# Second modulation product: six of its weight chunks summed on the Vector engine, with the buffers, semaphores and PE schedule that go with it

A Trainium2 kernel in raw Bass, reviewed for correctness before it was run.

## The reference

~~~python
import jax, jax.numpy as jnp
from jax import lax
import numpy as np
D_MODEL = 1024
BATCH = 1
SEQ = 128
DEPTH = 1
DEC_BATCH = 1
DEC_SEQ = 512
PAST_LEN = 128
GRID_W = 64
N_HEADS_M = 8
HEAD_DIM_M = 128
D_MLSTM = N_HEADS_M * HEAD_DIM_M
CHUNK = 64
POOL_WINDOWS = (2, 4, 8, 16)
N_POOL_GROUPS = 4
POOL_GROUP_DIM = 128
D_POOL = N_POOL_GROUPS * POOL_GROUP_DIM
N_EXPERT_GROUPS = 4
EXPERTS_PER_GROUP = 4
N_EXPERTS = N_EXPERT_GROUPS * EXPERTS_PER_GROUP
D_EXPERT = 512
TOP_K_IN_GROUP = 2
IN_SPLITS = (D_MLSTM, D_MLSTM, D_MLSTM, D_MLSTM, 4 * N_HEADS_M, D_POOL, D_MODEL, D_MODEL)
D_IN = 4 * D_MLSTM + 4 * N_HEADS_M + D_POOL + 2 * D_MODEL
GATE_OFFSET = 4 * D_MLSTM
EPS = 1e-6
NEG = -1e30
kernel_name = "hybrid_mlstm_pool_hiermoe_diffusion_step"
def _rmsnorm(x, g):
    xf = x.astype(jnp.float32)
    y = xf * lax.rsqrt(jnp.mean(xf * xf, axis=-1, keepdims=True) + EPS) * g.astype(jnp.float32)
    return y.astype(x.dtype)
def _mlstm_scan(q, k, v, log_i, log_f, C0, n0, m0):
    B, H, T, Dh = q.shape
    nc = T // CHUNK
    def to_chunks(a):
        return jnp.moveaxis(a.reshape(a.shape[:2] + (nc, CHUNK) + a.shape[3:]), 2, 0)
    xs = (to_chunks(q), to_chunks(k), to_chunks(v), to_chunks(log_i), to_chunks(log_f))
    lower = jnp.tril(jnp.ones((CHUNK, CHUNK), dtype=bool))
    def step(carry, inp):
        C, n, m = carry
        qc, kc, vc, ic, fc = inp
        b = jnp.cumsum(fc, axis=-1)
        dmat = jnp.where(lower, b[..., :, None] - b[..., None, :] + ic[..., None, :], NEG)
        inter = b + m[..., None]
        m_t = jnp.maximum(inter, jnp.max(dmat, axis=-1))
        w_intra = jnp.exp(dmat - m_t[..., None])
        w_inter = jnp.exp(inter - m_t)
        s = jnp.einsum('bhtd,bhsd->bhts', qc, kc) * w_intra
        num = w_inter[..., None] * jnp.einsum('bhtd,bhde->bhte', qc, C) + jnp.einsum('bhts,bhse->bhte', s, vc)
        den = w_inter * jnp.einsum('bhtd,bhd->bht', qc, n) + jnp.sum(s, axis=-1)
        h = num / jnp.maximum(jnp.abs(den), jnp.exp(-m_t))[..., None]
        b_last = b[..., -1]
        m_new = m_t[..., -1]
        w_state = jnp.exp(b_last[..., None] - b + ic - m_new[..., None])
        decay = jnp.exp(b_last + m - m_new)
        C_new = decay[..., None, None] * C + jnp.einsum('bhs,bhsd,bhse->bhde', w_state, kc, vc)
        n_new = decay[..., None] * n + jnp.einsum('bhs,bhsd->bhd', w_state, kc)
        return (C_new, n_new, m_new), h
    (C, n, m), hs = lax.scan(step, (C0, n0, m0), xs)
    h = jnp.moveaxis(hs, 0, 2).reshape(B, H, T, Dh)
    return h, C, n, m
def _mlstm_branch(q_raw, k_raw, v_raw, o_raw, gates, gn_gain, C0, n0, m0):
    B, T, _ = q_raw.shape
    def heads(a):
        return a.reshape(B, T, N_HEADS_M, HEAD_DIM_M).transpose(0, 2, 1, 3).astype(jnp.float32)
    q = heads(q_raw)
    k = heads(k_raw) * (HEAD_DIM_M ** -0.5)
    v = heads(v_raw)
    g = gates.astype(jnp.float32).transpose(0, 2, 1)
    i_f, f_f, i_b, f_b = jnp.split(g, 4, axis=1)
    C0 = C0.astype(jnp.float32); n0 = n0.astype(jnp.float32); m0 = m0.astype(jnp.float32)
    h_f, C_f, n_f, m_f = _mlstm_scan(q, k, v, i_f, jax.nn.log_sigmoid(f_f), C0[:, 0], n0[:, 0], m0[:, 0])
    def flip(a):
        return jnp.flip(a, axis=2)
    h_b, C_b, n_b, m_b = _mlstm_scan(flip(q), flip(k), flip(v), flip(i_b), flip(jax.nn.log_sigmoid(f_b)),
                                     C0[:, 1], n0[:, 1], m0[:, 1])
    h = h_f + flip(h_b)
    h = h * lax.rsqrt(jnp.mean(h * h, axis=-1, keepdims=True) + EPS)
    h = h.transpose(0, 2, 1, 3).reshape(B, T, D_MLSTM) * gn_gain.astype(jnp.float32)
    y = (h * jax.nn.sigmoid(o_raw.astype(jnp.float32))).astype(q_raw.dtype)
    C = jnp.stack([C_f, C_b], axis=1)
    n = jnp.stack([n_f, n_b], axis=1)
    m = jnp.stack([m_f, m_b], axis=1)
    return y, C, n, m
def _window_bounds(size, w):
    idx = jnp.arange(size)
    lo = jnp.clip(idx - w // 2, 0, size)
    hi = jnp.clip(idx - w // 2 + w, 0, size)
    return lo, hi
def _pool_1d(u, w):
    T = u.shape[1]
    cs = jnp.pad(jnp.cumsum(u, axis=1), ((0, 0), (1, 0), (0, 0)))
    lo, hi = _window_bounds(T, w)
    s = jnp.take(cs, hi, axis=1) - jnp.take(cs, lo, axis=1)
    return s / (hi - lo).astype(jnp.float32)[None, :, None]
def _pool_2d(g, w):
    R, W = g.shape[1], g.shape[2]
    integ = jnp.pad(jnp.cumsum(jnp.cumsum(g, axis=1), axis=2), ((0, 0), (1, 0), (1, 0), (0, 0)))
    rl, rh = _window_bounds(R, w)
    cl, ch = _window_bounds(W, w)
    def corner(ri, ci):
        return jnp.take(jnp.take(integ, ri, axis=1), ci, axis=2)
    s = corner(rh, ch) - corner(rl, ch) - corner(rh, cl) + corner(rl, cl)
    cnt = ((rh - rl)[:, None] * (ch - cl)[None, :]).astype(jnp.float32)
    return s / cnt[None, :, :, None]
def _pool_branch(u, w_pool_grp, pool_scale, rows):
    B, T, _ = u.shape
    uf = u.astype(jnp.float32)
    outs = []
    for gi, w in enumerate(POOL_WINDOWS):
        ug = uf[..., gi * POOL_GROUP_DIM:(gi + 1) * POOL_GROUP_DIM]
        if rows is None:
            pooled = _pool_1d(ug, w)
        else:
            pooled = _pool_2d(ug.reshape(B, rows, GRID_W, POOL_GROUP_DIM), w).reshape(B, T, POOL_GROUP_DIM)
        outs.append(pooled - ug)
    p = jnp.stack(outs, axis=2).astype(u.dtype)
    y = jnp.einsum('btgc,gcd->btgd', p, w_pool_grp).reshape(B, T, D_POOL)
    return y * pool_scale
def _hier_moe(h, w_router_grp, b_router_grp, w_router_exp, b_router_exp, w_exp_gate, w_exp_up, w_exp_down):
    B, T, D = h.shape
    ht = h.reshape(B * T, D)
    hf = ht.astype(jnp.float32)
    lg = hf @ w_router_grp.astype(jnp.float32) + b_router_grp.astype(jnp.float32)
    pg = jax.nn.softmax(lg, axis=-1)
    grp_oh = jax.nn.one_hot(jnp.argmax(lg, axis=-1), N_EXPERT_GROUPS, dtype=jnp.float32)
    p_top = jnp.sum(pg * grp_oh, axis=-1, keepdims=True)
    le = jnp.einsum('nd,dge->nge', hf, w_router_exp.astype(jnp.float32)) + b_router_exp.astype(jnp.float32)
    le_sel = jnp.einsum('nge,ng->ne', le, grp_oh)
    top_v, top_i = lax.top_k(le_sel, TOP_K_IN_GROUP)
    w2 = jax.nn.softmax(top_v, axis=-1) * p_top
    w_in_grp = jnp.sum(jax.nn.one_hot(top_i, EXPERTS_PER_GROUP, dtype=jnp.float32) * w2[..., None], axis=1)
    w_dense = (grp_oh[:, :, None] * w_in_grp[:, None, :]).reshape(B * T, N_EXPERTS)
    a = jnp.einsum('nd,edf->nef', ht, w_exp_gate)
    u = jnp.einsum('nd,edf->nef', ht, w_exp_up)
    act = jax.nn.silu(a) * u * w_dense.astype(ht.dtype)[..., None]
    out = jnp.einsum('nef,efd->nd', act, w_exp_down)
    return out.reshape(B, T, D)
def _layer(x, mod, C0, n0, m0, rows, g_norm1, w_in, b_in, gn_gain, w_pool_grp, pool_scale,
           w_proj_a, w_proj_b, w_out, g_norm2, w_router_grp, b_router_grp, w_router_exp,
           b_router_exp, w_exp_gate, w_exp_up, w_exp_down):
    shift1, scale1, gate1, shift2, scale2, gate2 = [m[:, None, :] for m in jnp.split(mod, 6, axis=-1)]
    h = _rmsnorm(x, g_norm1) * (1 + scale1) + shift1
    proj = h @ w_in + b_in
    split_at = [int(s) for s in np.cumsum(IN_SPLITS)[:-1]]
    q_raw, k_raw, v_raw, o_raw, gates, u_pool, g_a, g_b = jnp.split(proj, split_at, axis=-1)
    y_a, C, n, m = _mlstm_branch(q_raw, k_raw, v_raw, o_raw, gates, gn_gain, C0, n0, m0)
    y_b = _pool_branch(u_pool, w_pool_grp, pool_scale, rows)
    merged = jax.nn.sigmoid(g_a) * (y_a @ w_proj_a) + jax.nn.sigmoid(g_b) * (y_b @ w_proj_b)
    x = x + gate1 * (merged @ w_out)
    h2 = _rmsnorm(x, g_norm2) * (1 + scale2) + shift2
    x = x + gate2 * _hier_moe(h2, w_router_grp, b_router_grp, w_router_exp, b_router_exp,
                              w_exp_gate, w_exp_up, w_exp_down)
    return x, C, n, m
def setup_inputs(seed: int = 0) -> dict:
    key = jax.random.key(seed)
    ks = jax.random.split(key, 32)
    f32 = jnp.float32
    def nrm(k, shape, scale):
        return jax.random.normal(k, shape, f32) * scale
    b_in = nrm(ks[10], (DEPTH, D_IN), 0.02)
    fb = jax.random.uniform(ks[11], (DEPTH, 2, N_HEADS_M), f32, 3.0, 6.0)
    b_in = b_in.at[:, GATE_OFFSET + N_HEADS_M:GATE_OFFSET + 2 * N_HEADS_M].add(fb[:, 0])
    b_in = b_in.at[:, GATE_OFFSET + 3 * N_HEADS_M:GATE_OFFSET + 4 * N_HEADS_M].add(fb[:, 1])
    return {
        "x_prompt": nrm(ks[0], (BATCH, SEQ, D_MODEL), 1.0),
        "x_sample": nrm(ks[1], (DEC_BATCH, DEC_SEQ, D_MODEL), 1.0),
        "state_C": nrm(ks[2], (DEC_BATCH, DEPTH, 2, N_HEADS_M, HEAD_DIM_M, HEAD_DIM_M), 0.1),
        "state_n": nrm(ks[3], (DEC_BATCH, DEPTH, 2, N_HEADS_M, HEAD_DIM_M), 0.1),
        "state_m": nrm(ks[4], (DEC_BATCH, DEPTH, 2, N_HEADS_M), 1.0),
        "c": nrm(ks[5], (DEC_BATCH, D_MODEL), 1.0),
        "c_ctx": nrm(ks[6], (D_MODEL,), 1.0),
        "w_mod": nrm(ks[7], (DEPTH, D_MODEL, 6 * D_MODEL), 0.5 * D_MODEL ** -0.5),
        "b_mod": nrm(ks[8], (DEPTH, 6 * D_MODEL), 0.02),
        "g_norm1": 1.0 + nrm(ks[9], (DEPTH, D_MODEL), 0.02),
        "w_in": nrm(ks[12], (DEPTH, D_MODEL, D_IN), D_MODEL ** -0.5),
        "b_in": b_in,
        "gn_gain": 1.0 + nrm(ks[13], (DEPTH, D_MLSTM), 0.02),
        "w_pool_grp": nrm(ks[14], (DEPTH, N_POOL_GROUPS, POOL_GROUP_DIM, POOL_GROUP_DIM), POOL_GROUP_DIM ** -0.5),
        "pool_scale": 1.0 + nrm(ks[15], (DEPTH, D_POOL), 0.1),
        "w_proj_a": nrm(ks[16], (DEPTH, D_MLSTM, D_MODEL), D_MLSTM ** -0.5),
        "w_proj_b": nrm(ks[17], (DEPTH, D_POOL, D_MODEL), D_POOL ** -0.5),
        "w_out": nrm(ks[18], (DEPTH, D_MODEL, D_MODEL), D_MODEL ** -0.5),
        "g_norm2": 1.0 + nrm(ks[19], (DEPTH, D_MODEL), 0.02),
        "w_router_grp": nrm(ks[20], (DEPTH, D_MODEL, N_EXPERT_GROUPS), D_MODEL ** -0.5),
        "b_router_grp": nrm(ks[21], (DEPTH, N_EXPERT_GROUPS), 0.01),
        "w_router_exp": nrm(ks[22], (DEPTH, D_MODEL, N_EXPERT_GROUPS, EXPERTS_PER_GROUP), D_MODEL ** -0.5),
        "b_router_exp": nrm(ks[23], (DEPTH, N_EXPERT_GROUPS, EXPERTS_PER_GROUP), 0.01),
        "w_exp_gate": nrm(ks[24], (DEPTH, N_EXPERTS, D_MODEL, D_EXPERT), D_MODEL ** -0.5),
        "w_exp_up": nrm(ks[25], (DEPTH, N_EXPERTS, D_MODEL, D_EXPERT), D_MODEL ** -0.5),
        "w_exp_down": nrm(ks[26], (DEPTH, N_EXPERTS, D_EXPERT, D_MODEL), D_EXPERT ** -0.5),
        "g_final": 1.0 + nrm(ks[27], (D_MODEL,), 0.02),
    }
def reference(x_prompt, x_sample, state_C, state_n, state_m, c, c_ctx, w_mod, b_mod, g_norm1,
              w_in, b_in, gn_gain, w_pool_grp, pool_scale, w_proj_a, w_proj_b, w_out, g_norm2,
              w_router_grp, b_router_grp, w_router_exp, b_router_exp, w_exp_gate, w_exp_up,
              w_exp_down, g_final):
    rows = x_sample.shape[1] // GRID_W
    bp = x_prompt.shape[0]
    zC = jnp.zeros((bp, 2, N_HEADS_M, HEAD_DIM_M, HEAD_DIM_M), jnp.float32)
    zn = jnp.zeros((bp, 2, N_HEADS_M, HEAD_DIM_M), jnp.float32)
    zm = jnp.full((bp, 2, N_HEADS_M), NEG, jnp.float32)
    xp, xs = x_prompt, x_sample
    Cs, ns, ms = [], [], []
    for l in range(DEPTH):
        lw = (g_norm1[l], w_in[l], b_in[l], gn_gain[l], w_pool_grp[l], pool_scale[l], w_proj_a[l],
              w_proj_b[l], w_out[l], g_norm2[l], w_router_grp[l], b_router_grp[l], w_router_exp[l],
              b_router_exp[l], w_exp_gate[l], w_exp_up[l], w_exp_down[l])
        mod_ctx = jax.nn.silu(c_ctx)[None, :] @ w_mod[l] + b_mod[l]
        mod_lat = jax.nn.silu(c) @ w_mod[l] + b_mod[l]
        xp, C_l, n_l, m_l = _layer(xp, mod_ctx, zC, zn, zm, None, *lw)
        Cs.append(C_l); ns.append(n_l); ms.append(m_l)
        xs, _, _, _ = _layer(xs, mod_lat, state_C[:, l], state_n[:, l], state_m[:, l], rows, *lw)
    new_state_C = jnp.stack(Cs, axis=1)
    new_state_n = jnp.stack(ns, axis=1)
    new_state_m = jnp.stack(ms, axis=1)
    y_prompt = _rmsnorm(xp, g_final)
    y_sample = _rmsnorm(xs, g_final)
    return (y_prompt, y_sample, new_state_C, new_state_n, new_state_m)
_drawn_inputs = setup_inputs
def setup_inputs(seed=0):
    import zlib
    import numpy as np
    out = dict(_drawn_inputs(seed))
    spreads = {}
    factors = {'state_C': 5.872,
     'state_n': 8.0,
     'state_m': 8.0,
     'gn_gain': 8.0,
     'pool_scale': 3.068,
     'g_norm2': 4.693,
     'b_router_grp': 8.0,
     'b_router_exp': 8.0,
     'g_final': 3.116}
    for name, (base, spread) in spreads.items():
        noise = np.random.default_rng([zlib.crc32(name.encode()), seed]).standard_normal(out[name].shape)
        drawn = base * np.exp(spread * noise) if base else spread * noise
        out[name] = __import__('jax').numpy.asarray(drawn.astype(out[name].dtype))
    for name, factor in factors.items():
        out[name] = (out[name] * factor).astype(out[name].dtype)
    return out
~~~

## The kernel before

This version passed the check below.

Parts that the change does not touch are left out, as marked.

~~~python
import concourse.bass as bass
from concourse import mybir
from contextlib import ExitStack
import numpy as np
F32 = mybir.dt.float32
F32R = mybir.dt.float32r
I32 = mybir.dt.int32
BF16 = mybir.dt.bfloat16
ALU = mybir.AluOpType
ACT = mybir.ActivationFunctionType
AX = mybir.AxisListType.X
P = 128
D = 1024
KT = D // P
TC, TL = 128, 512
T = TC + TL
NT = T // P
NL = TL // P
HALF = T // 2
H = 8
DH = 128
V1 = DH + 1
R16 = 2 * H
GP = 48
WIN = (2, 4, 8, 16)
NG = len(WIN)
GW, GR = 64, TL // 64
PAD = 8
CH = 2048
NRAW = 4
EG, EE = 4, 4
NE = EG * EE
DE = 512
FT = DE // P
SLOTS = 128
ROUNDS = -(-T // SLOTS)
ECH = 6
ERAW, ESPL = 6, 4
RCH = NE * ECH
EPS = 1e-6
NEG = -1e30
SCALE = DH ** -0.5
LN_EXP = "natural_log_exp_and_others"
N_MOD1 = 8
N_QK, N_MOD2, N_V, N_O, N_U, N_G, N_B, N_A, N_OUT = 8, 16, 4, 4, 2, 8, 2, 4, 4
AT_M1, AT_QK = 1, N_MOD1 + 1
AT_V = N_MOD1 + N_QK + N_MOD2
AT_O = AT_V + N_V
AT_U = AT_O + N_O
AT_G = AT_U + N_U
AT_B = AT_G + N_G
AT_A = AT_B + N_B
AT_OUT = AT_A + N_A
N_DENSE = AT_OUT + N_OUT
C_ID, C_ONE, C_FWD, C_BWD, C_STRICT, C_IOTA, C_NEGF, C_NEGB = (P * i for i in range(8))
C_MF = 8 * P
C_MB = C_MF + 1
C_WT = C_MF + 2
C_LOW = C_WT + 4
C_THR = C_LOW + 16
C_EPS = C_THR + ROUNDS
C_TOK = C_EPS + 1
C_CMB = C_TOK + 4 * NT
C_SEL = C_CMB + 2
C_END = C_SEL + 8
B_IN, B_MOD, G_1, G_2, G_F, G_N, P_S, W_END = 0, 52, 100, 108, 116, 124, 132, 136
S_COL = 1088
S_C = S_COL + W_END
S_BG, S_M0, S_WR, S_BR = S_C + 16, S_C + 24, S_C + 32, S_C + 32 + KT * (EG + NE)
S_END = S_BR + 24
class Steps:
    def __init__(self, eng, sem):
        self.eng, self.sem, self.base, self.n = eng, sem, 0, 0
    def on(self, ins):
        ins.then_inc(self.sem, 1)
        self.n += 1
    def wait(self):
        self.eng.wait_ge(self.sem, self.base + self.n)
    def do(self, ins):
        self.on(ins)
        self.wait()
    def enter(self, base):
        self.base, self.n = base, 0
def split_no(c):
    if c == v_at(0):
        return N_QK + 1
    if c > AT_V:
        return N_QK + 1 + c - AT_V
    return (c - AT_QK) // 3 + 2 if c else 1
def qk_at(j):
    return AT_QK + 3 * (j - 1) if j else 0
def m2_at(g):
    return AT_QK + 1 + 3 * g if g < N_QK - 1 else AT_V - 1
def m2_chunk(i):
    return m2_at(i // 2) + i % 2
def v_at(i):
    return AT_V + i if i else AT_V - 2
def raw_slot(c):
    return (c - AT_O) % 2 if AT_O <= c < AT_G + 4 else c % NRAW
def raw_use(c):
    return sum(raw_slot(b) == raw_slot(c) for b in range(c))
def raw_uses(s):
# ... lines 103 to 109 left out
def layer_kernel(nc, x_d, small_d, wst_d, wg_d, wpool_d, st_d, rcnt_d,
                 wexp_d, xt_d, gf_d, bv_d, y_d, so_d, mo_d):
    ctx = ExitStack()
    with ctx:
        base = -(-nc.sbuf_base // 32) * 32
        ctx.enter_context(nc.sbuf_tensor("arena", [P, 207 * 256], F32))
        def at(name, kib, shape, dt=F32):
            return nc.alloc_sbuf_tensor_at(name, shape, dt, offset=base + int(kib * 1024))
        def sem(name):
            return ctx.enter_context(nc.semaphore(name))
# ... lines 120 to 144 left out
        ones_b = at("ones_b", 206.75, [P, P], BF16)
        raw = [at(f"raw{s}", 8 + 8 * s, [P, CH]) for s in range(NRAW)]
        whi = [at(f"whi{s}", 40 + 16 * s, [P, CH], F32R) for s in range(2)]
        wlo = [at(f"wlo{s}", 48 + 16 * s, [P, CH], F32R) for s in range(2)]
        hhi = at("hhi", 72, [P, KT, T], F32R)
        hlo = at("hlo", 92, [P, KT, T], F32R)
        hn = at("hn", 112, [P, KT, T])
        xT = at("xT", 132, [P, KT, T])
        rstd = at("rstd", 172.5, [P, T])
        QK = at("QK", 112, [P, 2 * H, T])
        Vt = at("Vt", 152, [P, NT, H, V1])
        U = at("U", 172.75, [P, NG, T])
        TMP = 182.75
        mrow1 = at("mrow1", TMP + 5, [P, 2, 512])
        wgr = at("wgr", TMP, [P, KT, GP])
        wgh = at("wgh", TMP + 1.5, [P, KT, GP], F32R)
        wgl = at("wgl", TMP + 3, [P, KT, GP], F32R)
        gI, gF, gA, gB, gC, gOne = (at(n, TMP + 5 + 2.5 * i, [R16, T])
                                    for i, n in enumerate(("gI", "gF", "gA", "gB", "gC", "gOne")))
        negM = at("negM", TMP + 22.5, [R16, T])
        QH, QL = whi, wlo
        csil = at("csil", 176.75, [P, KT, 32])
        vb = at("vb", 178.5, [P, D])
        mst = at("mst", 183, [P, 4, 2, KT])
        mrows = at("mrows", 184, [64, P])
        mrow = at("mrow", 185, [P, 512])
        owh, owl = at("owh", 24, [P, CH], F32R), at("owl", 32, [P, CH], F32R)
        DG = [[at(f"DG{p}{d}", 40 + 5 * p + 2.5 * d, [P, NT, P]) for d in range(2)]
              for p in range(2)]
        kw = [at(f"kw{d}", 50 + 1.5 * d, [P, 3, P]) for d in range(2)]
        kc = [[at(f"kc{p}{d}", 53 + p + 0.5 * d, [P, P]) for d in range(2)] for p in range(2)]
        qd = [at(f"qd{p}", 55 + 4 * p, [P, 2, TL]) for p in range(2)]
        wib = at("wib", 63, [P, 2, TL])
        nm = [at(f"nm{p}", 172.75 + 5 * p, [P, 2, T]) for p in range(2)]
        S = [at("S0", TMP, [P, NT, P]), at("S1", 67, [P, NT, P])]
# ... lines 180 to 183 left out
        Y = at("Y", 112, [P, KT, T])
        HO = at("HO", 132, [P, H, NT, P])
        sqh = [at(f"sqh{i}", 172.1875 + 0.25 * i, [P, P], BF16) for i in range(2)]
        TH = at("TH", 132, [P, 2 * KT, T])
        XP = [at(f"XP{i}", TMP + 2.5 * i, [P, GR, GW + 2 * PAD]) for i in range(2)]
        RP = [at(f"RP{i}", TMP + 5 + 3.75 * i, [P, 2 * GR - 1, GW]) for i in range(2)]
        rcnt = at("rcnt", TMP + 12.5, [P, NG, T])
        CP = [at(f"CP{i}", TMP + 22.5 + 0.625 * i, [P, TC + 2 * PAD]) for i in range(2)]
# ... lines 192 to 195 left out
        mgl = at("mgl", TMP, [P, KT, T], F32R)
        ohi = [at(f"ohi{s}", 72 + 16 * s, [P, CH], F32R) for s in range(2)]
        olo = [at(f"olo{s}", 80 + 16 * s, [P, CH], F32R) for s in range(2)]
        ht = [at(f"ht{s}", 104 + 4 * s, [P, D]) for s in range(2)]
        g2 = at("g2", 132, [P, 2, D])
# ... lines 201 to 206 left out
        h2T = [at(f"h2T{i}", (202.75, 32)[i], [P, KT, P]) for i in range(2)]
        eraw = raw + [at(f"eraw{s}", 172 + 8 * s, [P, CH]) for s in range(2)]
        ehi = whi + ohi
        elo = wlo + olo
# ... lines 211 to 227 left out
        RT = 148
# ... lines 229 to 249 left out
        modscr = nc.dram_tensor("modscr", (64, P), F32, kind="Internal").ap()
        negscr = nc.dram_tensor("negscr", (R16, T), F32, kind="Internal").ap()
        wiscr = nc.dram_tensor("wiscr", (R16, TL), F32, kind="Internal").ap()
        h2scr = nc.dram_tensor("h2scr", (T, D), F32, kind="Internal").ap()
        yscr = nc.dram_tensor("yscr", (1 + 2 * T, D), F32, kind="Internal").ap()
        ps = ctx.enter_context(nc.psum_tensor("ps", [P, 8, 512], F32))
# ... lines 256 to 261 left out
        d_const, d_st_wp, d_pool, d_xr, d_ms, d_row, d_ga, d_tail = (
            sem(n) for n in ("d_const", "d_st_wp", "d_pool", "d_xr", "d_ms", "d_row", "d_ga",
                             "d_tail"))
        d_xg, d_h2 = ([sem(f"{n}{s}") for s in range(2)] for n in ("d_xg", "d_h2"))
        d_sc = sem("d_sc")
        d_gb = [sem(f"d_gb{t}") for t in range(NT)]
        d_x = [sem(f"d_x{k}") for k in range(KT // 2)]
        raw_full = [sem(f"raw_full{s}") for s in range(NRAW)]
        raw_free = [sem(f"raw_free{s}") for s in range(NRAW)]
        hi_ready = sem("hi_ready")
        blk_ready, pair_free = sem("blk_ready"), [sem(f"pair_free{s}") for s in range(4)]
        o_hi, o_lo, s_sqh = sem("o_hi"), sem("o_lo"), sem("s_sqh")
        s_csil, s_sq, s_ssq, s_rstd, s_hn, s_hhi, s_hlo = (sem(n) for n in (
            "s_csil", "s_sq", "s_ssq", "s_rstd", "s_hn", "s_hhi", "s_hlo"))
        d_wg, s_gain = sem("d_wg"), sem("s_gain")
        s_wgh, s_wgl, s_gps, s_gate, s_lsg, s_grow, s_gtok = (sem(n) for n in (
            "s_wgh", "s_wgl", "s_gps", "s_gate", "s_lsg", "s_grow", "s_gtok"))
        s_init, s_mrow, s_modT = sem("s_init"), sem("s_mrow"), sem("s_modT")
        d_vb, d_rows = sem("d_vb"), sem("d_rows")
        d_nm, d_wib = [sem(f"d_nm{s}") for s in range(2)], sem("d_wib")
        q_ready, q_free, q_used, m_done, s_mT, v_ready, v_free, o_ready, o_free, s_gT = (
            sem(n) for n in ("q_ready", "q_free", "q_used", "m_done", "s_mT",
                             "v_ready", "v_free", "o_ready", "o_free", "s_gT"))
        s_mask, s_dc, s_cs, s_exp, s_qd, s_sc, s_sev, s_p, s_pv, pv_free, st_free, s_den = (
            sem(n) for n in ("s_mask", "s_dc", "s_cs", "s_exp", "s_qd", "s_sc", "s_sev", "s_p", "s_pv",
                             "pv_free", "st_free", "s_den"))
# ... lines 288 to 296 left out
        e_hi, e_lo, e_mm, e_th, e_act, e_part, e_aTp, e_aTh, e_aTl, e_xT, e_xgh, e_xgl, e_y = (
            sem(n) for n in ("e_hi", "e_lo", "e_mm", "e_th", "e_act", "e_part", "e_aTp", "e_aTh",
                             "e_aTl", "e_xT", "e_xgh", "e_xgl", "e_y"))
        f_a, f_b, f_c, f_y, f_sq, f_rs, f_out, s_out, s_sum1 = (sem(n) for n in (
            "f_a", "f_b", "f_c", "f_y", "f_sq", "f_rs", "f_out", "s_out", "s_sum1"))
        s_sto, p_go, v_go, y_sent = (sem(n) for n in ("s_sto", "pool_go", "dve_go", "y_sent"))
        g_sent, f_ps = sem("g_sent"), sem("f_ps")
# ... lines 304 to 306 left out
        E_U, E_PL, E_B, E_A, E_OUT = 2, 28, 34, 42, 50
        E_TH = [6, 7] + list(range(8, 24, 2)) + list(range(24, 28)) + [32, 33]
        E_Y = list(range(9, 25, 2))
        def chunk_used(eng, c):
            eng.wait_ge(raw_free[raw_slot(c)], raw_use(c) + 2)
        def freed(eng, e):
            eng.wait_ge(pair_free[e % 4], e // 4 + 2)
        def gate_at(f):
            return (f + KT) % (2 * KT)
        VAL_BANK, ST_BANK = [(6, 7, 4, 5, 6)] * (H - 1) + [(0, 1, 2, 3, 6)], 7
        CHAIN = ((1, 2, 3), (4, 3, 2))
        ROUND_STEPS = 15
        TILE_BANK, TAIL_BANK = (4, 6, 0, 2, 4), (0, 2, 6, 4, 0)
        @block.sync
        def _(sp):
# ... lines 322 to 332 left out
            for c in range(N_DENSE):
                s = raw_slot(c)
                sp.wait_ge(raw_free[s], raw_use(c) + 1)
                if c == AT_G + 4:
                    sp.wait_ge(blk_ready, E_U + 2)
                sp.dma_start(raw[s][:, :], wst_d[c, :, :]).then_inc(raw_full[s], 16)
                if c == m2_at(0) + 1:
                    sp.dma_start(vb[:, :], bv_d.partition_broadcast(P)).then_inc(d_vb, 16)
# ... lines 341 to 351 left out
            with sp.Fori(0, last_round) as r:
                for i in range(RCH):
                    s = i % ERAW
                    if i < NRAW:
                        sp.wait_ge(raw_free[i], raw_uses(i) + 1)
                        if i == 3:
                            sp.wait_ge(t_lg, NT - 1)
# ... lines 359 to 380 left out
                sp.reg_load(last_round, rounds_i[0:1, 0:1])
            for t in range(NT):
                for a in range(2 if t == NT - 1 else 1):
                    n = slice(a * D // 2, (a + 1) * D // 2) if t == NT - 1 else slice(0, D)
                    sp.wait_ge(f_out, t + 1 + a)
                    sp.dma_start(y_d[t, :, n], xr[:, t, n]).then_inc(s_out, 16)
            sp.wait_ge(s_out, 16 * (NT + 1))
            sp.wait_ge(s_sto, 32)
        @block.gpsimd
        def _(gp):
            st = Steps(gp, g_steps)
            gp.memset(gOne[:, :], 1.0).then_inc(s_init, 1)
            gp.memset(Vt[:, :, :, DH:V1], 1.0).then_inc(s_init, 1)
            gp.wait_ge(d_rows, 32)
            chunk_used(gp, m2_at(N_QK - 1) + 1)
            def load_maxima(h):
                if h >= 2:
                    gp.wait_ge(s_mask, 2 * h - 2)
                gp.dma_start(nm[h % 2][:, :, :], negscr.rearrange("(d h) t -> h d t", h=H)[h, :, :]
                             .partition_broadcast(P)).then_inc(d_nm[h % 2], 16)
            def load_inter(h):
                if h:
                    gp.wait_ge(s_qd, h)
                gp.dma_start(wib[:, :, :], wiscr.rearrange("(d h) t -> h d t", h=H)[h, :, :]
                             .partition_broadcast(P)).then_inc(d_wib, 16)
            load_maxima(0)
            gp.wait_ge(s_gtok, 1)
# ... lines 408 to 527 left out
        def _(act):
# ... lines 529 to 532 left out
            def split_hi(c, dst):
                act.wait_ge(raw_full[raw_slot(c)], (raw_use(c) + 1) * 16)
                act.activation(dst[:, :], raw[raw_slot(c)][:, :], ACT.Copy).then_inc(hi_ready, 1)
            def inv_rms(out, in_, n, sem_):
                st.do(act.activation(out, in_, ACT.Ln, bias=eps, scale=1.0 / n))
                act.activation(out, out, ACT.Exp, scale=-0.5).then_inc(sem_, 1)
            act.wait_ge(d_const, 16)
            act.activation(csil[:, :, 0:2], cin[:, :, :], ACT.Tanh, scale=0.5).then_inc(s_csil, 1)
            for k in range(KT):
                if k % 2 == 0:
                    act.wait_ge(d_x[k // 2], 16)
                act.activation(hn[:, k, :], xT[:, k, :], ACT.Square).then_inc(s_sq, 1)
            act.wait_ge(d_wg, 16)
            act.activation(wgh[:, :, :], wgr[:, :, :], ACT.Copy).then_inc(s_wgh, 1)
            act.preload_act_table_set(LN_EXP)
            split_hi(0, QH[0])
            act.wait_ge(s_ssq, 1)
            inv_rms(halves(rstd[:, :]), ps[:, 0:2, 0:HALF], D, s_rstd)
            for i in range(4):
                chunk_used(act, AT_M1 + 2 * i + 1)
                if i >= 2:
                    act.wait_ge(s_modT, i - 1)
                act.activation(mrow1[:, i % 2, :], ps[:, 4, :], ACT.Copy).then_inc(s_mrow, 1)
                act.wait_ge(s_gain, i + 1)
                for k in (2 * i, 2 * i + 1):
                    for c, a, b in ((0, 0, TC), (1, TC, T)):
                        act.activation(hn[:, k, a:b], hn[:, k, a:b], ACT.Identity,
                                       bias=mod[:, k, c:c + 1], scale=gain[:, k, c:c + 1])\
                           .then_inc(s_hn, 1)
                    act.wait_ge(s_hn, 2 * k + 2)
                    act.activation(hhi[:, k, :], hn[:, k, :], ACT.Copy).then_inc(s_hhi, 1)
            split_hi(qk_at(1), QH[1])
            act.wait_ge(s_gps, 1)
            act.activation(halves(gI[:, :]), ps[0:R16, 6:8, 0:HALF], ACT.Identity,
                           bias=bg[0:R16, :]).then_inc(s_gate, 1)
            act.activation(halves(gF[:, :]), ps[32:32 + R16, 6:8, 0:HALF], ACT.Identity,
                           bias=bg[32:32 + R16, :]).then_inc(s_gate, 1)
            act.wait_ge(s_lsg, 1)
            st.do(act.activation(gC[:, :], gC[:, :], ACT.Exp, scale=-1.0))
            act.activation(gC[:, :], gC[:, :], ACT.Ln, bias=cst[0:R16, C_ONE:C_ONE + 1])\
               .then_inc(s_gate, 1)
            def block_qk(e):
                act.wait_ge(q_ready, e + 1)
                act.activation(halves(QK[:, e, :]), ps[:, 2 * (e % 3):2 * (e % 3) + 2, 0:HALF],
                               ACT.Identity, bias=col[:, e:e + 1], scale=1.0 if e < H else SCALE)\
                   .then_inc(q_free, 1)
            def mod_row2(i):
                chunk_used(act, m2_chunk(KT * i + KT - 1))
                if i:
                    act.wait_ge(s_modT, i + 4)
                act.activation(mrow[:, :], ps[:, 6, :], ACT.Copy).then_inc(s_mrow, 1)
            block_qk(0)
            block_qk(1)
            for j in range(1, N_QK):
                act.wait_ge(q_used, j)
                split_hi(qk_at(j + 1) if j < N_QK - 1 else v_at(0), QH[(j + 1) % 2])
                block_qk(2 * j)
                block_qk(2 * j + 1)
                if j == 4:
                    mod_row2(0)
            act.wait_ge(q_used, N_QK)
            split_hi(AT_V + 1, QH[1])
            mod_row2(1)
            act.wait_ge(s_grow, 1)
            act.dma_start(negscr, negM[:, :]).then_inc(d_rows, 16)
            st.do(act.activation(gI[:, TC:T], gI[:, TC:T], ACT.Exp))
            act.dma_start(wiscr, gI[:, TC:T]).then_inc(d_rows, 16)
            act.wait_ge(s_mT, 1)
            st.do(act.activation(mrows[:, :], ps[0:64, 6, 0:P], ACT.Copy))
# ... lines 602 to 612 left out
            split_hi(AT_V + 3, QH[1])
            act.wait_ge(raw_free[raw_slot(AT_V + 2)], raw_use(AT_V + 2) + 2)
            def gate_hi(f):
                c, o = AT_O + f // 2, (f % 2) * D
                act.wait_ge(raw_full[raw_slot(c)], (raw_use(c) + 1) * 16)
                act.activation(owh[:, o:o + D], raw[raw_slot(c)][:, o:o + D], ACT.Copy)\
                   .then_inc(hi_ready if f % 2 else o_hi, 1)
            gate_hi(0)
# ... lines 621 to 657 left out
            act.wait_ge(d_ms, 16)
            act.wait_ge(d_rows, 32)
            for d in range(2):
                diag_exps(0, d)
# ... lines 662 to 748 left out
            def token_T(t):
# ... lines 750 to 752 left out
                if t == 1:
                    act.wait_ge(raw_free[3], raw_uses(3) + 1)
                act.activation(h2T[t % 2][:, :, :], ps[:, 6:8, :].rearrange("p b (k n) -> p (b k) n", n=P),
                               ACT.Copy).then_inc(t_ht, 1)
# ... lines 757 to 881 left out
        def _(dve):
            st = Steps(dve, v_steps)
            def split_lo(c, hi, lo):
                s = raw_slot(c)
                dve.wait_ge(hi_ready, split_no(c))
                dve.tensor_tensor(lo[:, :], raw[s][:, :], f32(hi[:, :]), ALU.subtract)\
                   .then_inc(raw_free[s], 1)
            def by(ap, shape):
                return ap.broadcast_to(shape)
            dve.sem_inc(v_free, 6)
            dve.memset(csil[:, :, 2:32], 0.0).then_inc(s_csil, 1)
            dve.wait_ge(d_const, 16)
            dve.wait_ge(s_csil, 2)
            sl = csil[:, :, 0:2]
            st.do(dve.scalar_tensor_tensor(sl, sl, 1.0, cin[:, :, :], ALU.add, ALU.mult))
            dve.tensor_scalar(sl, sl, 0.5, None, ALU.mult).then_inc(s_csil, 1)
            st.on(dve.tensor_scalar(col[:, 28:52], col[:, 28:52], 0.5, None, ALU.mult))
            st.on(dve.tensor_scalar(col[:, H:2 * H], col[:, H:2 * H], SCALE, None, ALU.mult))
            st.on(dve.tensor_scalar(half_gn[:, :], col[:, G_N:G_N + KT], 0.5, None, ALU.mult))
            for k in range(1, KT):
                dve.wait_ge(s_sq, k + 1)
                if k > 1:
                    dve.wait_ge(s_sum1, k - 1)
                dve.tensor_tensor(hn[:, 0, :], hn[:, 0, :], hn[:, k, :], ALU.add).then_inc(s_sum1, 1)
            dve.wait_ge(s_wgh, 1)
            dve.tensor_tensor(wgl[:, :, :], wgr[:, :, :], f32(wgh[:, :, :]), ALU.subtract)\
               .then_inc(s_wgl, 1)
            split_lo(0, QH[0], QL[0])
            def normalise(k):
                st.on(dve.tensor_tensor(hn[:, k, :], xT[:, k, :], rstd[:, :], ALU.mult))
            def input_lo(k):
                dve.wait_ge(s_hhi, k + 1)
                dve.tensor_tensor(hlo[:, k, :], hn[:, k, :], f32(hhi[:, k, :]), ALU.subtract)\
                   .then_inc(s_hlo, 1)
            dve.wait_ge(s_rstd, 1)
            for k in range(4):
                normalise(k)
# ... lines 919 to 937 left out
            dve.scalar_tensor_tensor(gC[:, :], gF[:, :], -1.0, gF[:, :], ALU.mult, ALU.max)\
               .then_inc(s_lsg, 1)
            dve.wait_ge(s_gate, 3)
            st.wait()
            st.do(dve.tensor_tensor(gF[:, :], gB[:, :], gC[:, :], ALU.subtract))
            def mod_add(i):
                dve.wait_ge(s_modT, i + 5)
                part = slice(16 + 16 * i, 32 + 16 * i)
                bias = col[:, B_MOD:B_MOD + 48][:, part].rearrange("p (g b) -> p b g", b=4)
                dve.tensor_tensor(mod[:, part, :].rearrange("p (g b) c -> p b g c", b=4),
                                  ps[:, 7, 0:32].rearrange("p (b g c) -> p b g c", b=4, c=2),
                                  by(bias.unsqueeze(3), [P, 4, 4, 2]), ALU.add).then_inc(m_done, 1)
            def splits_lo(j):
                o = (j + 1) % 2
                split_lo(qk_at(j + 1) if j < N_QK - 1 else v_at(0), QH[o], QL[o])
                if j == 5:
                    mod_add(0)
            mf, mb = cst[0:R16, C_MF:C_MF + 1], cst[0:R16, C_MB:C_MB + 1]
            segs = ((0, TC), (TC, T))
            def scans(dst_f, dst_b, src, initial, op):
                for (a, b), ini in zip(segs, initial):
                    st.on(dve.tensor_tensor_scan(dst_f[:, a:b], gOne[:, a:b], src[:, a:b], ini,
                                                 ALU.mult, op))
                    rev = slice(b - 1, a - 1 if a else None, -1)
                    st.on(dve.tensor_tensor_scan(dst_b[:, rev], gOne[:, rev], src[:, rev], ini,
                                                 ALU.mult, op))
                st.wait()
            def pick(dst, f, b):
                st.do(dve.tensor_scalar(f, f, mf, None, ALU.mult))
                st.do(dve.scalar_tensor_tensor(dst, b, mb, f, ALU.mult, ALU.add))
# ... lines 968 to 978 left out
            for c, src in ((0, gB), (1, gF)):
                st.on(dve.tensor_scalar(mlast[:, 3:4], src[:, TC - 1:TC], mf, None, ALU.mult))
                st.wait()
                st.do(dve.scalar_tensor_tensor(mlast[:, c:c + 1], src[:, 0:1], mb, mlast[:, 3:4],
                                               ALU.mult, ALU.add))
# ... lines 984 to 989 left out
            st.on(dve.scalar_tensor_tensor(ends[0][:, 0:3], gB[:, 2 * P:T:P], mb, ends[0][:, 0:3],
                                           ALU.mult, ALU.add))
            st.do(dve.scalar_tensor_tensor(ends[0][:, 3:4], m0[:, :], mb, ends[0][:, 3:4],
                                           ALU.mult, ALU.add))
            def by_tile(a):
                return a[:, TC:T].rearrange("r (t n) -> r t n", n=P)
            st.on(dve.tensor_tensor(by_tile(gI), by_tile(negM), by(ends[0].unsqueeze(2), [R16, NL, P]),
                                    ALU.add))
            st.on(dve.tensor_tensor(by_tile(gF), by_tile(gA), by(ends[1].unsqueeze(2), [R16, NL, P]),
                                    ALU.subtract))
            dve.tensor_scalar(gF[:, 0:TC], gA[:, 0:TC], mlast[:, 0:1], None, ALU.subtract)\
               .then_inc(s_grow, 1)
            for j in range(4, N_QK):
                splits_lo(j)
            split_lo(AT_V + 1, QH[1], QL[1])
            mod_add(1)
            dve.wait_ge(m_done, 2)
            for v, b in ((2, 24), (3, 40)):
                st.on(dve.tensor_copy(mst[:, v, :, :], mod[:, b:b + KT, :].rearrange("p k c -> p c k")))
            st.on(dve.tensor_scalar(mst[:, 0, :, :], mod[:, 16:24, :].rearrange("p k c -> p c k"), 0.5,
                                    None, ALU.mult))
            st.on(dve.scalar_tensor_tensor(mst[:, 1, :, :], mod[:, 32:40, :].rearrange(
                "p k c -> p c k"), 1.0, by(col[:, G_2:G_2 + KT].unsqueeze(1), [P, 2, KT]),
                ALU.add, ALU.mult))
            st.wait()
            dve.sem_inc(s_mst, 1)
            def value_rows(g, t):
# ... lines 1017 to 1040 left out
            def chunk_states(h):
                dve.wait_ge(s_dc, h + 1)
                st.wait()
                for x in range(3):
                    for d in range(2):
# ... lines 1046 to 1054 left out
                    if x < 2:
                        st.wait()
            def products(h):
                dve.wait_ge(s_sev, 3 * h + 3)
# ... lines 1059 to 1087 left out
            split_lo(AT_V + 3, QH[1], QL[1])
            dve.wait_ge(raw_free[raw_slot(AT_V + 3)], raw_use(AT_V + 3) + 2)
            def gate_lo(f):
                c, o = AT_O + f // 2, (f % 2) * D
# ... lines 1092 to 1095 left out
                dve.tensor_tensor(owl[:, o:o + D], raw[raw_slot(c)][:, o:o + D], f32(owh[:, o:o + D]),
                                  ALU.subtract).then_inc(raw_free[raw_slot(c)] if f % 2 else o_lo, 1)
            gate_lo(0)
            gate_lo(1)
# ... lines 1100 to 1283 left out
            for x in range(2):
                st.on(dve.tensor_tensor(mab[:, x, :, :].rearrange("p t (g e) -> p t g e", g=EG),
                                        by(oa[:, x, :, :].unsqueeze(2), [P, NT, EG, EE]), gb, ALU.mult))
            st.wait()
            four = [P, 2, NT, NE]
            def payload(x):
# ... lines 1290 to 1483 left out
        def _(pe):
            def mm(out, lhsT, rhs, start, stop):
                return nc.tensor.matmul(out, lhsT, rhs, start=start, stop=stop)
            def three(groups, lh, ll, rh, rl, start, stop):
                for l, r, a, b in ((lh, rh, start, False), (lh, rl, False, False),
                                   (ll, rh, False, stop)):
                    for out, cut in groups:
                        last = mm(out, l, cut(r), a, b)
# ... lines 1492 to 1501 left out
            def keep_busy(n):
                for _ in range(n):
                    mm(ps[:, 3, 0:2 * P], ident, cst[:, 0:2 * P], True, True)
            def chunk_split(c):
                pe.wait_ge(raw_free[raw_slot(c)], raw_use(c) + 2)
            def pair_empty(e):
                pe.wait_ge(pair_free[e % 4], e // 4 + 1)
            def dense(c, wh, wl, es, rh=hhi, rl=hlo, kt=KT):
                chunk_split(c)
                for b, e in enumerate(es):
                    pair_empty(e)
                    block_out(e, wh, wl, kt, b * kt * P, rh, rl).then_inc(blk_ready, 1)
            def mod_half(c, kh, bank):
                slot = raw_slot(c)
                pe.wait_ge(raw_full[slot], (raw_use(c) + 1) * 16)
                for kk in range(4):
                    last = nc.tensor.matmul(
                        ps[32 * kk:32 * kk + 32, bank, :], csil[:, 4 * kh + kk, :],
                        raw[slot][:, kk * 512:(kk + 1) * 512], start=kh == 0, stop=kh == 1,
                        tile_position=(0, 32 * kk))
                last.then_inc(raw_free[slot], 1)
            def mod2_product(i):
                c, k = m2_chunk(i), i % KT
                slot = raw_slot(c)
                pe.wait_ge(raw_full[slot], (raw_use(c) + 1) * 16)
                for g in range(4):
                    last = nc.tensor.matmul(
                        ps[32 * g:32 * g + 32, 6, :], csil[:, k, :], raw[slot][:, g * 512:(g + 1) * 512],
                        start=k == 0, stop=k == KT - 1, tile_position=(0, 32 * g))
                last.then_inc(raw_free[slot], 1)
            def mod_columns(rows, out):
                for b in range(4):
                    last = mm(out[:, 2 * b:2 * b + 2], rows[:, b * P:(b + 1) * P],
                              cst[:, C_CMB:C_CMB + 2], True, True)
                last.then_inc(s_modT, 1)
            def square_sums(sq, summed, done):
                pe.wait_ge(summed, KT - 1)
                for a in range(2):
                    last = mm(ps[:, a, 0:HALF], ones, sq[:, 0, a * HALF:(a + 1) * HALF], True, True)
                last.then_inc(done, 1)
            def keys_outer(k):
                pe.wait_ge(s_hlo, k + 1)
                last = three([(ps[0:GP, 6 + a, 0:HALF], cut_half(a)) for a in range(2)],
                             wgh[:, k, :], wgl[:, k, :], hhi[:, k, :], hlo[:, k, :],
# ... lines 1546 to 1554 left out
                        last.then_inc(q_ready, 1)
            def mod_pair(i):
                if i:
                    pe.wait_ge(s_mrow, i)
                mod_half(AT_M1 + 2 * i, 0, 4)
                mod_half(AT_M1 + 2 * i + 1, 1, 4)
            def mod_turned(i):
                if i:
                    pe.wait_ge(s_gain, i)
                pe.wait_ge(s_mrow, i + 1)
                mod_columns(mrow1[:, i % 2, :], ps[:, 5, 0:8])
            pe.wait_ge(d_const, 16)
            square_sums(hn, s_sum1, s_ssq)
            pe.wait_ge(s_csil, 3)
            mod_pair(0)
            mod_turned(0)
            mod_pair(1)
            pe.wait_ge(s_wgl, 1)
            pe.wait_ge(s_rstd, 1)
            chunk_split(0)
            keys_outer(0)
            mod_turned(1)
            keys_outer(1)
            mod_pair(2)
            keys_outer(2)
# ... lines 1580 to 1588 left out
            def block_q(j, b):
                chunk = qk_at(j)
                e = 2 * j + b
                if b == 0:
                    chunk_split(chunk)
                pe.wait_ge(q_free, e + 1)
                for k in range(KT):
# ... lines 1596 to 1601 left out
                pe.wait_ge(m_done, g)
                pe.wait_ge(s_mrow, 5 + g)
                for b in range(4):
                    last = mm(ps[:, 7, 8 * b:8 * b + 8], mrow[:, b * P:(b + 1) * P],
                              cst[:, C_SEL:C_SEL + 8], True, True)
                last.then_inc(s_modT, 1)
            for j in range(1, N_QK):
                block_q(j, 0)
                if j == 1:
                    pe.wait_ge(s_gate, 2)
                elif j == 5:
                    mod2_turned(0)
                mod2_product(2 * j - 2)
                block_q(j, 1)
                pe.sem_inc(q_used, 1)
                mod2_product(2 * j - 1)
            def value_block(c, t):
                u = c // 2 * NT + t
                w = c % 2
                if t == 0:
                    chunk_split(v_at(c))
                if c % 2 == 0:
                    if u < 6:
                        pe.wait_ge(q_free, 3 + 14 + u // 2)
                    pe.wait_ge(v_free, u + 1)
                for kk in range(4):
                    k = c % 2 * 4 + kk
                    last = three([(ps[:, (u + 2) % 6, :], lambda r, kk=kk: r[:, kk * 512:(kk + 1) * 512])],
# ... lines 1630 to 1632 left out
            def gate_rows():
                pe.wait_ge(s_grow, 1)
                pe.wait_ge(m_done, 2)
                for t in range(NT):
                    for src, o in ((gA, 0), (gC, 80), (gF, 160)):
                        last = nc.tensor.transpose(ps[:, 7, o + t * R16:o + (t + 1) * R16],
                                            src[:, t * P:(t + 1) * P], ident[0:R16, 0:R16])
                last.then_inc(s_gT, 1)
            for c in range(N_V):
                for t in range(NT):
                    value_block(c, t)
                    if c == 0 and t == 0:
                        mod2_product(N_MOD2 - 2)
                        mod2_product(N_MOD2 - 1)
                    if c == 0 and t == 2:
                        mod2_turned(1)
                    if c == 0 and t == 4:
                        pe.wait_ge(s_mst, 1)
                        nc.tensor.transpose(ps[0:64, 6, 0:P], mst[:, :, :, :].rearrange(
                            "p v c k -> p (v c k)"), ident).then_inc(s_mT, 1)
                    if c == 1 and t == 0:
                        gate_rows()
            def score(h, i):
                n = 3 * h + i
                if n >= 2:
                    pe.wait_ge(s_sev, n - 1)
                q, k = QK[:, h, :], QK[:, H + h, :]
                for x, t in enumerate(range(1, NT) if i < 2 else (0, 0)):
                    out, kt = ps[:, n % 2, x * P:(x + 1) * P], k[:, t * P:(t + 1) * P]
                    if i == 0 or (i == 2 and x == 0):
                        last = mm(out, kt, q[:, t * P:(t + 1) * P], True, True)
                    else:
                        last = nc.tensor.transpose(out, kt, ident)
                last.then_inc(s_sc, 1)
            def gate_quarter(f, a, b):
                if a == 0 and b == 0:
                    if f % 2:
                        chunk_split(AT_O + f // 2)
                    else:
                        pe.wait_ge(o_lo, f // 2 + 1)
                    if f:
                        pe.wait_ge(o_free, f)
                for k in range(4 * b, 4 * b + 4):
                    o = ((f % 2) * KT + k) * P
                    last = three([(ps[:, 2 + a, 0:HALF], cut_half(a))], owh[:, o:o + P], owl[:, o:o + P],
                                 hhi[:, k, :], hlo[:, k, :], k == 0, k == KT - 1)
                if a == 1 and b == 1:
                    last.then_inc(o_ready, 1)
            def states(h):
# ... lines 1682 to 1691 left out
            def values(h):
# ... lines 1693 to 1729 left out
                last.then_inc(s_pv, 1)
            pe.wait_ge(q_free, 3 + 2 * N_QK)
            pe.wait_ge(v_free, 6 + 6)
            for i in range(3):
# ... lines 1734 to 2072 left out
_OUTS = (("y", (NT, P, D)), ("so", (P, 2, H, V1)), ("mo", (R16, 1)))
def kernel(**inputs):
# ... lines 2075 to 2078 left out
    for name, a in _layout(inputs).items():
        arrays["in_" + name] = a = np.ascontiguousarray(a)
        args.append(nc.dram_tensor("in_" + name, a.shape, mybir.dt.from_np(a.dtype),
                                   kind="ExternalInput").ap())
    for name, shape in _OUTS:
        args.append(nc.dram_tensor("out_" + name, shape, F32, kind="ExternalOutput").ap())
# ... lines 2085 to 2093 left out
~~~

## The change

The second half of the modulation product (chunks i = 8..15) loads the PE, its chunks 8..13 during the Q/K phase. The change takes chunks 8..13 off the PE. The Vector engine multiplies each chunk by its per-partition `csil` scalar and accumulates into `acc[0]` and `acc[1]`, one per conditioning vector. The PE then does a single partition sum through the one-hot weights `take`, on top of the two chunks it still multiplies itself. `acc` borrows the space of `Vt`, so the ones column of `Vt` is written later, and the turn, transpose and gate-row steps each move later by one value block.

~~~diff
--- before.py
+++ after.py
@@ -51,8 +51,9 @@
 AT_B = AT_G + N_G
 AT_A = AT_B + N_B
 AT_OUT = AT_A + N_A
 N_DENSE = AT_OUT + N_OUT
+M2_SUM = range(8, 14)
 C_ID, C_ONE, C_FWD, C_BWD, C_STRICT, C_IOTA, C_NEGF, C_NEGB = (P * i for i in range(8))
 C_MF = 8 * P
 C_MB = C_MF + 1
 C_WT = C_MF + 2
@@ -162,8 +163,10 @@
         gI, gF, gA, gB, gC, gOne = (at(n, TMP + 5 + 2.5 * i, [R16, T])
                                     for i, n in enumerate(("gI", "gF", "gA", "gB", "gC", "gOne")))
         negM = at("negM", TMP + 22.5, [R16, T])
         QH, QL = whi, wlo
+        acc = [at(f"acc{x}", 152 + 8 * x, [P, CH]) for x in range(2)]
+        take = at("take", 173, [P, 2, 32])
         csil = at("csil", 176.75, [P, KT, 32])
         vb = at("vb", 178.5, [P, D])
         mst = at("mst", 183, [P, 4, 2, KT])
         mrows = at("mrows", 184, [64, P])
@@ -270,10 +273,10 @@
         raw_free = [sem(f"raw_free{s}") for s in range(NRAW)]
         hi_ready = sem("hi_ready")
         blk_ready, pair_free = sem("blk_ready"), [sem(f"pair_free{s}") for s in range(4)]
         o_hi, o_lo, s_sqh = sem("o_hi"), sem("o_lo"), sem("s_sqh")
-        s_csil, s_sq, s_ssq, s_rstd, s_hn, s_hhi, s_hlo = (sem(n) for n in (
-            "s_csil", "s_sq", "s_ssq", "s_rstd", "s_hn", "s_hhi", "s_hlo"))
+        s_csil, s_sq, s_ssq_m2, s_rstd, s_hn, s_hhi, s_hlo = (sem(n) for n in (
+            "s_csil", "s_sq", "s_ssq_m2", "s_rstd", "s_hn", "s_hhi", "s_hlo"))
         d_wg, s_gain = sem("d_wg"), sem("s_gain")
         s_wgh, s_wgl, s_gps, s_gate, s_lsg, s_grow, s_gtok = (sem(n) for n in (
             "s_wgh", "s_wgl", "s_gps", "s_gate", "s_lsg", "s_grow", "s_gtok"))
         s_init, s_mrow, s_modT = sem("s_init"), sem("s_mrow"), sem("s_modT")
@@ -389,11 +392,12 @@
         @block.gpsimd
         def _(gp):
             st = Steps(gp, g_steps)
             gp.memset(gOne[:, :], 1.0).then_inc(s_init, 1)
+            gp.wait_ge(d_rows, 32)
+            gp.wait_ge(s_ssq_m2, 2)
+            chunk_used(gp, m2_at(N_QK - 1) + 1)
             gp.memset(Vt[:, :, :, DH:V1], 1.0).then_inc(s_init, 1)
-            gp.wait_ge(d_rows, 32)
-            chunk_used(gp, m2_at(N_QK - 1) + 1)
             def load_maxima(h):
                 if h >= 2:
                     gp.wait_ge(s_mask, 2 * h - 2)
                 gp.dma_start(nm[h % 2][:, :, :], negscr.rearrange("(d h) t -> h d t", h=H)[h, :, :]
@@ -545,9 +549,9 @@
             act.wait_ge(d_wg, 16)
             act.activation(wgh[:, :, :], wgr[:, :, :], ACT.Copy).then_inc(s_wgh, 1)
             act.preload_act_table_set(LN_EXP)
             split_hi(0, QH[0])
-            act.wait_ge(s_ssq, 1)
+            act.wait_ge(s_ssq_m2, 1)
             inv_rms(halves(rstd[:, :]), ps[:, 0:2, 0:HALF], D, s_rstd)
             for i in range(4):
                 chunk_used(act, AT_M1 + 2 * i + 1)
                 if i >= 2:
@@ -576,9 +580,12 @@
                 act.activation(halves(QK[:, e, :]), ps[:, 2 * (e % 3):2 * (e % 3) + 2, 0:HALF],
                                ACT.Identity, bias=col[:, e:e + 1], scale=1.0 if e < H else SCALE)\
                    .then_inc(q_free, 1)
             def mod_row2(i):
-                chunk_used(act, m2_chunk(KT * i + KT - 1))
+                if i:
+                    act.wait_ge(s_ssq_m2, 2)
+                else:
+                    chunk_used(act, m2_chunk(KT - 1))
                 if i:
                     act.wait_ge(s_modT, i + 4)
                 act.activation(mrow[:, :], ps[:, 6, :], ACT.Copy).then_inc(s_mrow, 1)
             block_qk(0)
@@ -946,13 +953,33 @@
                 bias = col[:, B_MOD:B_MOD + 48][:, part].rearrange("p (g b) -> p b g", b=4)
                 dve.tensor_tensor(mod[:, part, :].rearrange("p (g b) c -> p b g c", b=4),
                                   ps[:, 7, 0:32].rearrange("p (b g c) -> p b g c", b=4, c=2),
                                   by(bias.unsqueeze(3), [P, 4, 4, 2]), ALU.add).then_inc(m_done, 1)
+            def mod_sum(i):
+                c, k = m2_chunk(i), i % KT
+                slot = raw_slot(c)
+                dve.wait_ge(raw_full[slot], (raw_use(c) + 1) * 16)
+                if i == M2_SUM[0]:
+                    st.on(dve.tensor_scalar(acc[0][:, :], raw[slot][:, :], csil[:, k, 0:1], None, ALU.mult))
+                    dve.tensor_scalar(acc[1][:, :], raw[slot][:, :], csil[:, k, 1:2], None, ALU.mult)\
+                       .then_inc(raw_free[slot], 1)
+                    return
+                before = m2_chunk(i - 1)
+                st.wait()
+                dve.wait_ge(raw_free[raw_slot(before)], raw_use(before) + 2)
+                st.on(dve.scalar_tensor_tensor(acc[0][:, :], raw[slot][:, :], csil[:, k, 0:1], acc[0][:, :],
+                                               ALU.mult, ALU.add))
+                dve.scalar_tensor_tensor(acc[1][:, :], raw[slot][:, :], csil[:, k, 1:2], acc[1][:, :],
+                                         ALU.mult, ALU.add).then_inc(raw_free[slot], 1)
             def splits_lo(j):
                 o = (j + 1) % 2
                 split_lo(qk_at(j + 1) if j < N_QK - 1 else v_at(0), QH[o], QL[o])
+                if 2 * j - 2 in M2_SUM:
+                    mod_sum(2 * j - 2)
                 if j == 5:
                     mod_add(0)
+                if 2 * j - 1 in M2_SUM:
+                    mod_sum(2 * j - 1)
             mf, mb = cst[0:R16, C_MF:C_MF + 1], cst[0:R16, C_MB:C_MB + 1]
             segs = ((0, TC), (TC, T))
             def scans(dst_f, dst_b, src, initial, op):
                 for (a, b), ini in zip(segs, initial):
@@ -998,8 +1025,11 @@
             st.on(dve.tensor_tensor(by_tile(gF), by_tile(gA), by(ends[1].unsqueeze(2), [R16, NL, P]),
                                     ALU.subtract))
             dve.tensor_scalar(gF[:, 0:TC], gA[:, 0:TC], mlast[:, 0:1], None, ALU.subtract)\
                .then_inc(s_grow, 1)
+            st.do(dve.memset(take[:, :, :], 0.0))
+            for x in range(2):
+                st.on(dve.memset(take[:, x, x:x + 1], 1.0))
             for j in range(4, N_QK):
                 splits_lo(j)
             split_lo(AT_V + 1, QH[1], QL[1])
             mod_add(1)
@@ -1526,10 +1556,18 @@
                 pe.wait_ge(raw_full[slot], (raw_use(c) + 1) * 16)
                 for g in range(4):
                     last = nc.tensor.matmul(
                         ps[32 * g:32 * g + 32, 6, :], csil[:, k, :], raw[slot][:, g * 512:(g + 1) * 512],
-                        start=k == 0, stop=k == KT - 1, tile_position=(0, 32 * g))
+                        start=i in (0, M2_SUM[-1] + 1), stop=i == KT - 1, tile_position=(0, 32 * g))
                 last.then_inc(raw_free[slot], 1)
+            def mod2_summed():
+                chunk_split(m2_chunk(M2_SUM[-1]))
+                for x in range(2):
+                    for g in range(4):
+                        last = nc.tensor.matmul(
+                            ps[32 * g:32 * g + 32, 6, :], take[:, x, :], acc[x][:, g * 512:(g + 1) * 512],
+                            start=False, stop=x == 1, tile_position=(0, 32 * g))
+                last.then_inc(s_ssq_m2, 1)
             def mod_columns(rows, out):
                 for b in range(4):
                     last = mm(out[:, 2 * b:2 * b + 2], rows[:, b * P:(b + 1) * P],
                               cst[:, C_CMB:C_CMB + 2], True, True)
@@ -1563,9 +1601,9 @@
                     pe.wait_ge(s_gain, i)
                 pe.wait_ge(s_mrow, i + 1)
                 mod_columns(mrow1[:, i % 2, :], ps[:, 5, 0:8])
             pe.wait_ge(d_const, 16)
-            square_sums(hn, s_sum1, s_ssq)
+            square_sums(hn, s_sum1, s_ssq_m2)
             pe.wait_ge(s_csil, 3)
             mod_pair(0)
             mod_turned(0)
             mod_pair(1)
@@ -1610,12 +1648,14 @@
                 if j == 1:
                     pe.wait_ge(s_gate, 2)
                 elif j == 5:
                     mod2_turned(0)
-                mod2_product(2 * j - 2)
+                if 2 * j - 2 not in M2_SUM:
+                    mod2_product(2 * j - 2)
                 block_q(j, 1)
                 pe.sem_inc(q_used, 1)
-                mod2_product(2 * j - 1)
+                if 2 * j - 1 not in M2_SUM:
+                    mod2_product(2 * j - 1)
             def value_block(c, t):
                 u = c // 2 * NT + t
                 w = c % 2
                 if t == 0:
@@ -1643,15 +1683,17 @@
                     value_block(c, t)
                     if c == 0 and t == 0:
                         mod2_product(N_MOD2 - 2)
                         mod2_product(N_MOD2 - 1)
-                    if c == 0 and t == 2:
+                    if c == 0 and t == 1:
+                        mod2_summed()
+                    if c == 0 and t == 3:
                         mod2_turned(1)
-                    if c == 0 and t == 4:
+                    if c == 1 and t == 0:
                         pe.wait_ge(s_mst, 1)
                         nc.tensor.transpose(ps[0:64, 6, 0:P], mst[:, :, :, :].rearrange(
                             "p v c k -> p (v c k)"), ident).then_inc(s_mT, 1)
-                    if c == 1 and t == 0:
+                    if c == 1 and t == 1:
                         gate_rows()
             def score(h, i):
                 n = 3 * h + i
                 if n >= 2:
~~~

## The check

The check is the build for the chip, then a run in the instruction-level simulator with its race detector on. The run must end, and the outputs must be finite and agree with the reference within bounds. The ways it can end:

A. it passes
B. a data race: two accesses to the same memory (SBUF, PSUM or DRAM) that nothing orders, a PSUM bank conflict among them
C. a semaphore race: a wait that different increments can meet, or an increment or clear that is not ordered with a wait and can change what the wait sees
D. deadlock or hang: instructions wait on each other for ever, whether the build finds the cycle, the simulator stops, or the run times out
E. NaN or inf turns up in an output or on the way
F. wrong values: finite, but they differ from the reference by more than the check allows
G. a read of memory that was never written or still holds another tile's data, or an access out of bounds
H. the build refuses the kernel: no space, an operand or instruction that the hardware rules do not allow, or a check of the builder such as low-precision accumulation
I. the chip stops the program with an error

## The review, before the run

**Arithmetic.** For i = 8..13, k = 0..5. `acc[x][p,n]` sums `csil[p,k,x]*raw[p,n]`. `take[:, x, :]` is one-hot in column x, so row 32g+x of bank 6 receives the partition sum and the other rows receive zero. This is the row layout that `mod2_product` writes. Chunks 14 and 15 supply k = 6 and 7, so all eight k are covered once.

**PSUM bank 6.** `start=i in (0, M2_SUM[-1] + 1)` starts the second group at i = 14. Chunk 15 and all eight summed matmuls use `start=False`. Each output fills a 32-partition quadrant, so the start at 14 clears everything later accumulated. Row 0 was read out before: `mod2_turned(0)` waits `s_mrow` for 5. Value blocks use banks 0..5 only. ACT reads row 1 after `s_ssq_m2` reaches 2, and the PE's next write there waits on `s_mst`, which lies behind that read.

**Raw slots.** Chunks 22, 23, 25, 26, 28, 29 use slots 2, 3, 1, 2, 0, 1. Each still gives exactly one `raw_free` increment, on the second Vector op. The first op reads the same slot and is covered by in-order completion. The old code relies on the same thing where ACT reads `gI` after `s_grow`.

**acc read-after-write.** `st.wait()` covers `acc[0]`. The wait on the previous chunk's `raw_free` covers `acc[1]`: for i = 11 it is slot 1 at 8, which is the initial one plus chunks 1, 5, …, 25.

**Cycles.**
- Chunk 26 needs `mod_sum(8)`, 27 needs `mod_sum(9)`, and 29 and 30 need `mod_sum(10)` and `mod_sum(11)`. 32 and 33 need `mod_sum(12)` and `mod_sum(13)`.
- Every one of these precedes, in Vector order, the split or sum that needs the loaded chunk; chunk 32 goes to the PE.
- `mod_add(0)` sits between sums 8 and 9. It needs only `mod2_turned(0)`, which the PE reaches in j = 5 after `block_q(5, 0)`.
- ACT's `mod_row2(1)` waits for `mod2_summed`, which needs only chunk 29 and value blocks 0 and 1. ACT's last Q/K evacuations come earlier.
- The transpose now follows `value_block(1, 0)`, which needs chunk 33 split. `s_mst` already lay behind `split_lo(AT_V + 1, ...)`, so no new dependency appears.

**Memory reuse.**
- `acc` spans 152..168 KiB inside `Vt` (152..172.16). `xT` and `QK` end at 152.
- The ones memset now waits `s_ssq_m2 >= 2`, after the PE has read `acc`.
- Value rows reach `Vt` only after `mod_add(1)`, which waits on a PE product issued behind `mod2_summed`.
- The memset and the value rows touch disjoint bytes. Interleaved unordered writes were already accepted on `csil` (columns 0:2 by ACT, 2:32 by DVE).
- `take` at 173..173.25 lies in dead `rstd`, whose readers are earlier Vector ops, and in `nm[0]`. The `nm[0]` load follows the gp wait for 2.
- `csil` also lies under `nm[0]`, and its new Vector readers finish before `mod2_summed`.

**take initialisation.** The zero fill is waited before the ones are written. Both precede the sums whose `raw_free` the PE waits on.

**Merged semaphore.** `s_ssq_m2` gets one increment from `square_sums` and one from `mod2_summed`, both on the PE. The second is ordered after ACT's wait for 1 through `s_rstd`. No extra semaphore is allocated.

**Least trusted.** The waits on `s_init` are not shown. Its second increment, on the `Vt` memset, now comes after `d_rows` and therefore after `s_grow` and the Vector scans. If the scans waited for `s_init` at 2 to read `gOne`, the kernel would stop for good. An increment on each memset suggests separate waits, 1 for `gOne` and 2 for `Vt`. A wait for 2 at the state stage is safe, because gp's memset depends on nothing after it.

Numerics stay fp32 with only the summation order changed. Scalar operands are [P,1], as in existing calls. Matmul shapes match the old ones.

Chances: A 0.74, B 0.05, C 0.03, D 0.10, E 0.01, F 0.03, G 0.02, H 0.01, I 0.01.

Forecast: A

## The result

The version passed the check. It also gave the right result on a Trainium2 chip.

## Why

The check passed and the result was right on the chip. The code printed shows what orders most of the accesses that the change touches. No run with a part left out is shown, so the slips below are reasoning and not run.

**`acc` inside `Vt`.** `acc` covers 152 to 168 KiB. `Vt` runs from 152 to about 172.2 KiB.
- The ones column of `Vt` is now written after `gp.wait_ge(d_rows, 32)` and `gp.wait_ge(s_ssq_m2, 2)`. The second increment of `s_ssq_m2` sits on the last matmul of `mod2_summed`, the last reader of `acc`.
- The ACT engine issues both `d_rows` DMAs after `mod_row2(1)`, which itself waits for 2. The first wait therefore already implies the second.
- The value rows of `Vt` are defined after `mod_add(1)`. That step waits for a PE product issued after `mod2_summed`.
- Had the memset kept its old place, nothing would have ordered it against the Vector writes of `acc`, and the sums would have overwritten those of the ones that lie under `acc`.

**The running sum on the Vector engine.** Each trip after the one for i = 8 reads what the previous trip wrote.
- `st.wait()` covers `acc[0]`, and the wait on the previous chunk's `raw_free` covers `acc[1]`.
- For i = 11 the previous chunk is 25. `raw_use(25)` is 6, so the wait is for 8: the initial free plus chunks 1, 5, 9, 13, 17, 21 and 25.
- Without the second wait, `acc[1]` would, for i = 9, 11 and 13, be a same-engine read-after-write with no wait on the write, only the `acc[0]` update and, for i = 9, `mod_add(0)` between.
- The PE's read of `acc[0]` rests on a later Vector instruction's increment, as does the refill of the raw slot. The race detector accepted both.

**Accumulation in PSUM bank 6.** The new group starts at i = 14 through `start=i in (0, M2_SUM[-1] + 1)`. The product for i = 15 and the eight summed matmuls then add to it.
- The Trainium skill's page on PSUM says a start clears the bits of one bank over the quadrants written, and each tile here fills one quadrant.
- Had the old `start=k == 0` stayed, i = 14 has k = 6 and would have added to the first half's row. A start inside `mod2_summed` would have dropped the products for i = 14 and 15.
- ACT's read of the first row is ordered by `mod2_turned(0)`, which waits for `s_mrow` at 5. The transpose that writes the bank next waits for `s_mst`, which lies behind ACT's second read.

**Who waits for whom.** In Vector order the sums of chunks 22 and 23 come before the split of 27, those of 25 and 26 before the split of 30, and those of 28 and 29 before the split of 33.
- These are the slot predecessors: 23 for 27, 26 for 30, 29 for 33. No load waits for a sum that comes after the load's own user.
- `split_lo(AT_V + 1, ...)` comes before `mod_add(1)` in Vector order. The transpose's wait for `s_mst` therefore already implied that split, and moving it behind `value_block(1, 0)`, which needs the split, adds no new dependency.

**The merged semaphore.** Both increments come from the PE. ACT's wait for 1 cannot be met by the second, because the PE waits for `s_rstd` in between and ACT raises that after its wait.

**`take`.** The zero fill is waited for before the ones are written. The `st.wait()` in the trip for i = 9 covers the ones before the PE can pass `chunk_split(m2_chunk(M2_SUM[-1]))`.

**Not settled.** The waits on `s_init` are left out. The pass shows that none of them closes a cycle with the later memset, but not which value each waits for. The margin to the value bounds is not shown either.

## On a chip

A simulator pass leaves open how real timing treats the repeated Vector updates of `acc`: the Trainium skill's page on VectorE reports stale same-engine reads between consecutive instructions when no semaphore stands between. The code has a wait before each such read, and the chip run gave the right result. How many chip runs that covers is not shown.

## The review in hindsight

The forecast of A was right. The deciding steps were the memory reuse ("The ones memset now waits `s_ssq_m2 >= 2`, after the PE has read `acc`") and the walk through the slot predecessors, chunk by chunk.

One step was too narrow. The review says that `mod2_summed` "needs only chunk 29 and value blocks 0 and 1". The PE also runs `mod2_product(N_MOD2 - 2)` and `mod2_product(N_MOD2 - 1)` before it, so chunks 31 and 32 must have been loaded, and 32 follows the sum of 28. This closes no cycle, since chunk 27 is split and chunk 28 summed without help from anything later on the PE.

The doubt about `s_init` was fair, because its waits are left out. The pass answers it.

## What to carry to other kernels

When a scratch buffer borrows the space of a tensor that is filled early, move that early fill behind the scratch buffer's last reader, then check every wait on the fill's semaphore for a new cycle. When part of a PSUM accumulation group moves to another engine, find again which matmul starts the group, since the old start condition may no longer pick the first one. When an engine takes over the freeing of load slots, list each slot's next load and check that nothing earlier in that engine's order waits for that load, directly or through another engine.
